# A change to a kernel

A Trainium2 kernel in raw Bass. Each change is traced through the code before it is run; then its result is given, and at the end why.

## The inputs

From the reference program:

~~~python
D_MODEL = 1024
BATCH = 1
SEQ = 512
DEPTH = 1
N_ATTN_HEADS = 8
HEAD_DIM = 64
ATTN_WIDTH = N_ATTN_HEADS * HEAD_DIM
POOL_WIDTH = D_MODEL - ATTN_WIDTH
POOL_WINDOWS = (2, 4, 8, 16)
N_POOL_GROUPS = len(POOL_WINDOWS)
POOL_GROUP = POOL_WIDTH // N_POOL_GROUPS
IN_WIDTH = 3 * ATTN_WIDTH + POOL_WIDTH
MOBA_BLOCK = 256
MOBA_TOPK = 3
QUERY_CHUNK = 32
D_FF = 4 * D_MODEL
EPS = 1e-6
N_MEM = 256
R_HEAD = 64
R_HEADS = D_MODEL // R_HEAD
R_WIDTH = R_HEADS * R_HEAD
R_LORA_W = 64
R_LORA_A = 64
R_LORA_G = 160
LNX_EPS = 64e-5
N_HEADS = 16
N_KV = 4
N_HG = N_HEADS // N_KV
CMP_BLOCK = 32
CMP_STRIDE = 16
CMP_HIDDEN = 256
SEL_BLOCK = 64
SEL_TOPK = 16
WINDOW = 512
Q_BLOCK = 32
FORCE_SCORE = 1e4
REL_BUCKETS = 32
REL_MAX_DIST = 128
CA_HEADS = 4
CA_HEAD_DIM = D_MODEL // CA_HEADS
D_FF_2 = 2816
CONV_W = 3
NORM_EPS = 1e-6
QK_EPS = 1e-6
RWKV_COLS = 3 * R_WIDTH + R_LORA_W + R_LORA_A + R_LORA_G
NSA_KV = N_KV * HEAD_DIM
GATE_COLS = 2 * D_MODEL
_drawn_inputs = setup_inputs
def setup_inputs(seed=0):
    out = dict(first_inputs(seed))
    for name, value in second_inputs(seed + 1).items():
        if name != "x":
            out[name + "_2"] = value
    return out
def setup_inputs(seed=0):
    import zlib
    import numpy as np
    out = dict(_drawn_inputs(seed))
    spreads = {}
    factors = {'norm_mix': 3.377,
     'pool_scale': 4.211,
     'norm_mlp': 2.721,
     'rel_bias_2': 195.312,
     'norm_mix_2': 4.297,
     'rwkv_w2_2': 4.836,
     'rwkv_a0_2': 4.141,
     'rwkv_kk_2': 44.296,
     'rwkv_ka_2': 5.61,
     'rwkv_lnx_w_2': 64.0,
     'rwkv_lnx_b_2': 64.0,
     'nsa_q_gain_2': 26.073,
     'nsa_k_gain_2': 26.021,
     'cmp_pe_k_2': 8.0,
     'cmp_pe_v_2': 26.664,
     'norm_cross_2': 8.0,
     'norm_mem_2': 8.0,
     'ca_q_gain_2': 8.0,
     'ca_k_gain_2': 8.0,
     'norm_ffn_2': 28.702,
     'ffn_conv_b_2': 38.498}
    for name, (base, spread) in spreads.items():
        noise = np.random.default_rng([zlib.crc32(name.encode()), seed]).standard_normal(out[name].shape)
        drawn = base * np.exp(spread * noise) if base else spread * noise
        out[name] = __import__('jax').numpy.asarray(drawn.astype(out[name].dtype))
    for name, factor in factors.items():
        out[name] = (out[name] * factor).astype(out[name].dtype)
    return out
~~~

## The kernel

This version passes the check below. Parts that the changes do not touch are left out, as marked.

~~~python
from contextlib import ExitStack
import concourse.bass as bass
import numpy as np
from concourse import mybir
F32 = mybir.dt.float32
F32R = mybir.dt.float32r
ACT = mybir.ActivationFunctionType
ALU = mybir.AluOpType
AX = mybir.AxisListType
P = 128
S = 512
D = 1024
DT_ = D // P
# ... lines 14 to 37 left out
def bucket_of(dist):
    n = np.maximum(dist, 0)
    nf = np.maximum(n, 1).astype(np.float32)
    large = 16 + (np.log(nf / 16) / np.log(128 / 16) * 16).astype(np.int32)
# ... lines 42 to 81 left out
def vec_columns():
    at = 0
    for name, n in (("norm_mix", 8), ("norm_mlp", 8), ("norm_final", 8), ("pool_scale", 4), ("norm_mix_2", 8),
                    ("mu", 27), ("w0", 8), ("a0", 8), ("k_k", 8), ("k_a", 8), ("r_k", 8), ("lnx_w", 8), ("lnx_b", 8),
                    ("norm_cross", 8), ("norm_mem", 8), ("norm_ffn", 8), ("conv", 3 * FT2), ("conv_b", FT2),
# ... lines 87 to 91 left out
class Core:
    def __init__(self, nc, ctx):
        self.nc, self.ctx = nc, ctx
        self.units = []
        self.split = []
        self.n_used = 0
        self.n_acc = 0
        self.n_aux = 0
        self.count = {}
        self.stages = []
# ... lines 102 to 125 left out
    def set_up(self):
# ... lines 127 to 139 left out
        self.square_ready = sem("square_ready")
        self.square_used = sem("square_used")
# ... lines 142 to 200 left out
    def split_product(self, pe, out, units, src, wait=False, m=P):
        at = 0
        for u in units:
# ... lines 204 to 207 left out
            for c in range(kc):
                if wait:
# ... lines 210 to 212 left out
            for c in range(kc):
                if wait:
# ... lines 215 to 226 left out
class Stage:
    def __init__(self, k):
        self.k = k
        k.stages.append(self)
    def sync(self, sp):
        pass
    def tensor(self, pe):
        pass
    def vector(self, dve):
        pass
    def scalar(self, act):
        pass
    def gpsimd(self, pool):
        pass
class InverseRoot:
    def __init__(self, k, t, n, eps, floor=False):
        self.k, self.t, self.n, self.eps, self.floor = k, t, n, eps, floor
        self.at = k.reserve("root", 1)
    def take_mean(self, dve):
        k = self.k
        k.wait_acc_full(dve, self.t)
        op = ALU.max if self.floor else ALU.add
        dve.tensor_scalar(k.root_in[:, 0:self.n], k.acc(self.t)[:, 0:self.n], self.eps, None, op).then_inc(
            k.acc_drained[self.t % NA], 1)
    def guess(self, act):
        k, n = self.k, self.n
        k.wait_acc_drained(act, self.t)
        k.after_act(act, act.activation(k.root_ln[:, 0:n], k.root_in[:, 0:n], ACT.Ln))
        act.activation(k.root_y[:, 0:n], k.root_ln[:, 0:n], ACT.Exp, scale=-0.5).then_inc(k.root_ready, 1)
    def refine(self, dve):
        k, n = self.k, self.n
        y, r, m = k.root_y[:, 0:n], k.root[:, 0:n], k.root_in[:, 0:n]
        dve.wait_ge(k.root_ready, self.at + 1)
        k.after_dve(dve, dve.tensor_tensor(r, y, y, ALU.mult))
        k.after_dve(dve, dve.scalar_tensor_tensor(r, r, -0.5, m, ALU.mult, ALU.mult))
# ... lines 262 to 270 stand in the diff
        self.sq0 = k.reserve("square", DT_)
        self.used0 = k.reserve("used", DT_ - 1)
# ... lines 273 to 285 stand in the diff
        pe.wait_ge(k.const_loaded, 16)
        k.open_acc(pe, self.t)
        if self.gradual:
            pe.wait_ge(k.square_used, self.used0 + DT_ - 1)
            pe.matmul(k.acc(self.t)[:, 0:self.n], k.const("ones"), k.square[:, 3, 0:self.n], start=True,
                      stop=True).then_inc(k.acc_full, 1)
            return
        for j in range(DT_):
            pe.wait_ge(k.square_ready, self.sq0 + j + 1)
            mm = pe.matmul(k.acc(self.t)[:, 0:self.n], k.const("ones"), k.square[:, j % 2, 0:self.n],
                           start=(j == 0), stop=(j == DT_ - 1))
            mm.then_inc(k.square_used if j < DT_ - 1 else k.acc_full, 1)
    def gpsimd(self, pool):
        k, total = self.k, self.k.square[:, 3, 0:self.n]
        for j in range(1, DT_ if self.gradual else 1):
            pool.wait_ge(k.square_ready, self.sq0 + j + 1)
            if j > 1:
                pool.wait_ge(k.square_used, self.used0 + j - 1)
            pool.tensor_tensor(total, k.square[:, 0, 0:self.n] if j == 1 else total, k.square[:, j % 2, 0:self.n],
                               ALU.add).then_inc(k.square_used, 1)
    def vector(self, dve):
        k = self.k
        self.root.take_mean(dve)
        dve.wait_ge(k.vec_loaded, 16)
        r = self.root.refine(dve)
        for j in range(DT_):
            dve.scalar_tensor_tensor(self.dst[:, j, :], self.src[:, j, :], k.vec(self.gain, j), r,
                                     ALU.mult, ALU.mult).then_inc(k.xn_ready, 1)
class Project(Stage):
    def __init__(self, k, outs, src, wait_src, drains, groups=(8,), kind="features", m=P, n=S):
        super().__init__(k)
        self.src, self.wait_src, self.drains, self.groups, self.kind, self.m, self.n = (
            src, wait_src, drains, groups, kind, m, n)
        self.outs = outs
        self.ts, self.us = [], []
        for _ in range(outs):
            t = k.take_acc()
            self.ts.append(t)
            self.us.append([k.take_unit(t, kc * m) for kc in groups])
# ... lines 325 to 351 left out
    def run(self, eng, name):
        for t, drain in zip(self.ts, self.drains):
# ... lines 354 to 362 left out
    def __init__(self, k, name, src, hi, lo, wait_src, alone=False):
        super().__init__(k)
        self.alone = alone
        self.src, self.hi, self.lo, self.wait_src = src, hi, lo, wait_src
        self.tiles = src.shape[1]
        self.hi_ready = k.sem(f"{name}_hi_ready")
        self.lo_ready = [k.sem(f"{name}_lo_even_ready"), k.sem(f"{name}_lo_odd_ready")]
# ... lines 370 to 382 left out
        for j in range(0, self.tiles, 1 if self.alone else 2):
            self.rest(pool, j)
    def vector(self, dve):
        for j in range(1, self.tiles, 2):
            if not self.alone:
                self.rest(dve, j)
class SplitStage(Stage):
    def __init__(self, k, after):
        super().__init__(k)
        self.ts, self.us = [], []
        self.begun, self.then = after is not None, None
        if after is not None:
            after.then = self
    def take(self, n=UNIT, groups=1):
        t = self.k.take_acc()
        self.ts.append(t)
        sizes = [n] if groups == 1 else [kc * P for kc in groups]
        self.us.append([self.k.take_split(t, size, last=(i == len(sizes) - 1)) for i, size in enumerate(sizes)])
        return t
    def tensor(self, pe):
        pass
    def convert_first(self, eng, convert):
        if not self.begun:
            for u in self.us[0]:
                convert(eng, u)
    def convert_next(self, eng, convert, i):
        for u in self.us[i + 1] if i + 1 < len(self.us) else self.then.us[0] if self.then else []:
            convert(eng, u)
class Begin(SplitStage):
    def __init__(self, k):
        super().__init__(k, None)
    def vector(self, dve):
        self.convert_next(dve, self.k.convert_lo, -1)
    def scalar(self, act):
        self.convert_next(act, self.k.convert_hi, -1)
# ... lines 418 to 424 stand in the diff
        k = self.k
        for i, t in enumerate(self.ts):
            k.open_acc(pe, t)
            k.split_product(pe, k.acc(t), self.us[i], self.src, self.wait and i == 0)
    def run(self, eng, name, convert):
        self.convert_first(eng, convert)
        for i, t in enumerate(self.ts):
# ... lines 432 to 437 stand in the diff
        self.run(act, "scalar", self.k.convert_hi)
def copy_out(k, dst, scale=1.0, m=P, n=S):
    def scalar(act, t):
        k.wait_acc_full(act, t)
        act.activation(dst, k.acc(t)[0:m, 0:n], ACT.Copy, scale=scale).then_inc(k.acc_drained[t % NA], 1)
    return {"scalar": scalar}
def copy_tokens(k, dst, m, blocks=NT):
    def scalar(act, t):
        k.wait_acc_full(act, t)
        src = k.acc(t)[:, 0:blocks * m].rearrange("p (b m) -> p b m", m=m)
        act.activation(dst, src, ACT.Copy).then_inc(k.acc_drained[t % NA], 1)
    return {"scalar": scalar}
def scale_out(k, dst, gain):
    def scalar(act, t):
        k.wait_acc_full(act, t)
        act.activation(dst, k.acc(t), ACT.Copy, scale=gain).then_inc(k.acc_drained[t % NA], 1)
    return {"scalar": scalar}
def add_residual(k, x):
    def vector(dve, t):
        k.wait_acc_full(dve, t)
        dve.tensor_tensor(x, x, k.acc(t), ALU.add).then_inc(k.acc_drained[t % NA], 1)
    return {"vector": vector}
class Hidden:
    def __init__(self, k, hi, lo, tmp):
        self.k, self.hi, self.lo, self.tmp = k, hi, lo, tmp
        self.relu_ready = k.sem("mlp_relu_ready")
        self.hi_ready = k.sem("mlp_hi_ready")
        self.squared = k.sem("mlp_squared")
        self.lo_ready = k.sem("mlp_lo_ready")
    def drain(self, n):
        k = self.k
        relu, square = self.tmp[:, n % 2, :], self.tmp[:, 2 + n % 2, :]
        hi, lo = self.hi[n // 8 % 2][:, n % 8, :], self.lo[n // 8 % 2][:, n % 8, :]
        def scalar(act, t):
# ... lines 472 to 476 left out
            act.activation(hi, relu, ACT.Square).then_inc(self.hi_ready, 1)
        def vector(dve, t):
            k.wait_acc_drained(dve, t)
            dve.tensor_tensor(square, relu, relu, ALU.mult).then_inc(self.squared, 1)
            dve.wait_ge(self.squared, n + 1)
            dve.wait_ge(self.hi_ready, n + 1)
            dve.tensor_tensor(lo, square, hi.bitcast(F32), ALU.subtract).then_inc(self.lo_ready, 1)
# ... lines 484 to 486 left out
class HiddenGroup:
    def __init__(self, hidden, g):
        self.hidden, self.first = hidden, 8 * g
        self.hi, self.lo = hidden.hi[g % 2], hidden.lo[g % 2]
        self.drains = [hidden.drain(8 * g + i) for i in range(8)]
# ... lines 492 to 495 left out
class Load(Stage):
    def __init__(self, k, x, consts, vecs, weights):
        super().__init__(k)
        self.x, self.consts, self.vecs, self.w = x, consts, vecs, weights
    def sync(self, sp):
# ... lines 501 to 504 left out
        for g, n, _, _ in k.units:
            if g >= RING:
                _, _, acc, split = k.units[g - RING]
                if split is None:
# ... lines 509 to 513 left out
    def __init__(self, k, u, sums, mixed, cat, u_ts):
        super().__init__(k)
        self.u, self.sums, self.mixed, self.cat, self.u_ts = u, sums, mixed, cat, u_ts
        self.ts = [k.take_acc() for _ in range(4)]
        self.g = k.take_unit(self.ts[-1], 4 * P)
        self.mixed_ready = k.sem("pool_mixed_ready")
# ... lines 520 to 557 left out
    def __init__(self, q, keys, values, table, lo, gate=None, compressed=None, last=True, ready=()):
        self.q, self.keys, self.values, self.table, self.lo = q, keys, values, table, lo
        self.gate, self.compressed, self.last, self.ready = gate, compressed, last, ready
# ... lines 561 to 563 left out
class Attention(Stage):
    def __init__(self, k, name, heads, dst, buf):
        super().__init__(k)
        self.heads, self.dst, self.b = heads, dst, buf
        self.aux0 = k.n_aux
        sem = lambda s: k.sem(f"{name}_{s}")
        self.s_full = sem("scores_full")
        self.s_drained = sem("scores_drained")
        self.max_ready = sem("max_ready")
        self.p_ready = sem("probs_ready")
        self.scaled = sem("probs_scaled")
        self.t_full = sem("probs_t_full")
        self.t_drained = sem("probs_t_drained")
        self.pv_done = sem("values_done")
        self.t_at, self.pair, self.pv_at = [], [], []
        t = v = 0
        fresh = True
        for h in heads:
            self.t_at.append(t)
            t += 3 if h.compressed is None else 4
            if fresh and h.lo == 0:
                acc = k.take_acc()
            h.first = fresh
            fresh = h.last
            self.pair.append(acc)
            h.closes = h.last and h.lo == HD
            self.pv_at.append(v)
            v += 0 if h.closes else 1
# ... lines 592 to 596 left out
    def scores(self, pe, u):
        k, h = self.k, self.heads[u]
        for wait in h.ready:
            wait(pe)
# ... lines 601 to 618 left out
    def probs_t(self, pe, u):
# ... lines 620 to 622 left out
        for part, blocks in enumerate(((0,), (1,), (2, 3))):
            out = self.open_t(pe, self.t_at[u] + (h.compressed is not None) + part)
# ... lines 625 to 629 left out
    def values(self, pe, u):
# ... lines 631 to 637 left out
        if h.compressed is not None:
# ... lines 639 to 641 left out
        for j in range(NT):
            if j < 3:
                pe.wait_ge(self.t_drained, t + j + 1)
            mm = pe.matmul(out[:, j * P:S], h.values(j), pt[:, COL[j]:COL[j] + S - j * P],
                           start=(h.first and h.compressed is None and j == 0), stop=(h.last and j == NT - 1))
        mm.then_inc(k.acc_full if h.closes else self.pv_done, 1)
    def tensor(self, pe):
# ... lines 649 to 653 left out
        for u in range(n):
# ... lines 655 to 658 left out
            if self.heads[u].compressed is not None:
# ... lines 660 to 675 left out
    def scale(self, dve, u):
# ... lines 677 to 680 left out
        if h.gate is not None:
# ... lines 682 to 718 left out
    def move_t(self, act, u, part):
        k = self.k
        c = self.heads[u].compressed is not None
# ... lines 722 to 733 left out
    def scalar(self, act):
        n = len(self.heads)
        self.exps(act, 0)
        for u in range(n):
            if u + 1 < n:
                self.exps(act, u + 1)
            if self.heads[u].compressed is not None:
# ... lines 741 to 744 left out
    def __init__(self, k, q, keys, table, gates, mx, wait_q, waits):
        super().__init__(k)
        self.q, self.keys, self.table, self.gates, self.mx, self.wait_q, self.waits = (
            q, keys, table, gates, mx, wait_q, waits)
        self.ts = [k.take_acc() for _ in range(4)]
        self.shifted = k.sem("compressed_shifted")
        self.p_ready = k.sem("compressed_probs")
        self.done = k.sem("compressed_scaled")
# ... lines 753 to 799 left out
class ProjectNorm(Stage):
    def __init__(self, k, outs, src, wait_src, raw, dst, gain, mean, span=1, n=S, eps=EPS):
        super().__init__(k)
        self.outs, self.src, self.wait_src, self.raw, self.dst, self.gain, self.mean, self.span, self.n = (
            outs, src, wait_src, raw, dst, gain, mean, span, n)
        self.ts, self.us, self.mt, self.roots = [], [], [], []
        for i in range(outs + 1):
            if i < outs:
                t = k.take_acc()
                self.ts.append(t)
                self.us.append(k.take_unit(t))
            if i >= 1 and i % span == 0:
                self.mt.append(k.take_acc())
                self.roots.append(InverseRoot(k, self.mt[-1], n, eps))
        self.sq0 = k.reserve("square", outs)
        self.ready0 = k.reserve("xn", outs)
    def wait_dst(self, eng, i):
        eng.wait_ge(self.k.xn_ready, self.ready0 + i + 1)
    def tensor(self, pe):
        k = self.k
        for i in range(self.outs + 1):
# ... lines 821 to 829 left out
            if i >= 1 and i % self.span == 0:
                t = self.mt[i // self.span - 1]
                k.open_acc(pe, t)
                for r in range(self.span):
                    j = i - self.span + r
                    pe.wait_ge(k.square_ready, self.sq0 + j + 1)
                    mm = pe.matmul(k.acc(t)[:, 0:self.n], k.const(self.mean), k.square[:, j % 4, 0:self.n],
                                   start=(r == 0), stop=(r == self.span - 1))
                mm.then_inc(k.acc_full, 1)
    def scalar(self, act):
        k = self.k
        for i in range(self.outs + 1):
            if i < self.outs:
# ... lines 843 to 847 left out
                act.activation(k.square[:, i % 4, 0:self.n], k.acc(t)[:, 0:self.n], ACT.Square).then_inc(
                    k.square_ready, 1)
                act.wait_ge(k.square_ready, self.sq0 + i + 1)
# ... lines 851 to 853 left out
    def vector(self, dve):
        k = self.k
        for a, root in enumerate(self.roots):
            root.take_mean(dve)
            r = root.refine(dve)
            for i in range(a * self.span, (a + 1) * self.span):
                dve.scalar_tensor_tensor(self.dst(i), self.raw(i), self.gain(i), r, ALU.mult, ALU.mult).then_inc(
# ... lines 861 to 863 left out
    def __init__(self, k, rows, wide, comp):
        self.k = k
        self.rows, self.wide, self.comp = rows, wide, comp
        self.cleared = k.sem("wide_table_cleared")
        self.hi_moved = k.sem("table_hi_moved")
        self.banks = []
        for c0 in range(S // 2, S, 16):
            self.banks.append((wide[:, :, c0:c0 + 16], [OH_OFF + (S - P) - c for c in range(c0, c0 + 16)]))
        for i in range(NT):
            for c0, c1 in ((0, 16), (16, NCMP)):
                self.banks.append((comp[:, :, i * NCMP + c0:i * NCMP + c1],
                                   [OH_OFF - 31 + P * i - 16 * c for c in range(c0, c1)]))
        self.ts = []
# ... lines 877 to 894 left out
        for n, t, dst, starts in self.share(i):
# ... lines 896 to 899 left out
        for _, t, dst, starts in self.share(i):
# ... lines 901 to 904 left out
class SplitProjectNorm(SplitStage):
    def __init__(self, k, outs, src, raw, dst, gain, mean, span=1, after=None, tables=None):
        super().__init__(k, after)
        self.tables = tables
        self.outs, self.src, self.raw, self.dst, self.gain, self.mean, self.span = outs, src, raw, dst, gain, mean, span
        self.mt, self.roots = [], []
        for i in range(outs + 1):
            if i < outs:
                self.take()
                if tables:
                    tables.take()
            if i >= 1 and i % span == 0:
                self.mt.append(k.take_acc())
                self.roots.append(InverseRoot(k, self.mt[-1], S, EPS))
        self.sq0 = k.reserve("square", outs)
        self.ready0 = k.reserve("xn", outs)
    def wait_dst(self, eng, i):
        eng.wait_ge(self.k.xn_ready, self.ready0 + i + 1)
    def tensor(self, pe):
        k = self.k
        for i in range(self.outs + 1):
            if i < self.outs:
                k.open_acc(pe, self.ts[i])
                k.split_product(pe, k.acc(self.ts[i]), self.us[i], self.src, wait=(i == 0))
                if self.tables:
                    self.tables.tensor(pe, i)
            if i >= 1 and i % self.span == 0:
                t = self.mt[i // self.span - 1]
                k.open_acc(pe, t)
                for r in range(self.span):
                    j = i - self.span + r
                    pe.wait_ge(k.square_ready, self.sq0 + j + 1)
                    mm = pe.matmul(k.acc(t), k.const(self.mean), k.square[:, j % 4, :], start=(r == 0),
                                   stop=(r == self.span - 1))
                mm.then_inc(k.acc_full, 1)
    def scalar(self, act):
        k = self.k
        self.convert_first(act, k.convert_hi)
        for i in range(self.outs + 1):
            if i < self.outs:
# ... lines 945 to 950 left out
                act.activation(k.square[:, i % 4, :], k.acc(t), ACT.Square).then_inc(k.square_ready, 1)
                act.wait_ge(k.square_ready, self.sq0 + i + 1)
# ... lines 953 to 957 left out
    def vector(self, dve):
        k = self.k
        self.convert_first(dve, k.convert_lo)
        for i in range(self.outs + 1):
# ... lines 962 to 965 left out
            if i >= 1 and i % self.span == 0:
# ... lines 967 to 969 left out
                for j in range(i - self.span, i):
                    dve.scalar_tensor_tensor(self.dst(j), self.raw(j), self.gain(j), r, ALU.mult, ALU.mult).then_inc(
                        k.xn_ready, 1)
class TableRows(Stage):
    def __init__(self, k, rel, rel_last, bucket, tab, hot_in, hot, rows, wait_free):
        super().__init__(k)
        self.rel, self.rel_last, self.bucket, self.tab, self.hot_in, self.hot, self.rows, self.wait_free = (
            rel, rel_last, bucket, tab, hot_in, hot, rows, wait_free)
        self.loaded = k.sem("rel_bias_loaded")
        self.loaded2 = k.sem("rel_last_loaded")
        self.hot_loaded = k.sem("one_hot_loaded")
        self.tab_ready = k.sem("bias_rows_ready")
        self.hi_ready = k.sem("bias_rows_hi_ready")
        self.ready = k.sem("table_operands_ready")
# ... lines 984 to 1003 left out
class Compress(Stage):
    def __init__(self, k, src, swapped, raw_ready, staged, raw, tmp, hid, keys_raw, keys, values):
        super().__init__(k)
        self.src, self.swapped, self.raw_ready, self.staged = src, swapped, raw_ready, staged
        self.raw, self.tmp, self.hid = raw, tmp, hid
        self.keys_raw, self.keys, self.values = keys_raw, keys, values
        self.swap_done = [k.sem(f"halves_swapped_{n}") for n in "kv"]
        self.staged_ready = k.sem("blocks_ready")
        self.tanh_in = k.sem("gelu_inner_ready")
        self.tanh_out = k.sem("gelu_tanh_ready")
        self.hid_ready = k.sem("hidden_ready")
        self.ht, self.hu = [], []
        for _ in range(2):
            self.ht.append(k.take_acc())
            self.hu.append([k.take_unit(self.ht[-1]) for _ in range(4)])
        self.tt = [k.take_acc() for _ in range(2)]
        self.kt, self.mt, self.vt = k.take_acc(), k.take_acc(), k.take_acc()
        self.u2 = k.take_unit(self.vt, 384)
        self.root = InverseRoot(k, self.mt, 124, EPS)
        self.sq0 = k.reserve("square", 1)
        self.ready0 = k.reserve("xn", 1)
# ... lines 1025 to 1065 left out
    def scalar(self, act):
# ... lines 1067 to 1080 left out
        act.activation(k.square[:, 0, 0:124], k.acc(self.kt)[:, 0:124], ACT.Square).then_inc(k.square_ready, 1)
        act.wait_ge(k.square_ready, self.sq0 + 1)
# ... lines 1083 to 1090 left out
    def tensor(self, pe):
# ... lines 1092 to 1118 left out
        pe.wait_ge(k.square_ready, self.sq0 + 1)
        pe.matmul(k.acc(self.mt)[:, 0:124], k.const("head_mean"), k.square[:, 0, 0:124], start=True,
# ... lines 1121 to 1130 left out
    def __init__(self, k, src, dst, waits):
        super().__init__(k)
        self.src, self.dst, self.waits = src, dst, waits
        self.done = k.sem("keys_spread")
# ... lines 1135 to 1144 left out
class Gates(Stage):
    def __init__(self, k, g, wait):
        super().__init__(k)
        self.g, self.wait = g, wait
        self.ready = k.sem("gates_ready")
    def vector(self, dve):
        self.wait(dve)
        dve.tensor_scalar(row(self.g), row(self.g), 0.5, 0.5, ALU.mult, ALU.add).then_inc(self.ready, 1)
        dve.wait_ge(self.ready, 1)
class Gated(SplitStage):
    def __init__(self, k, y, xn, merged, tanh, first, wait_merged=None, after=None):
        super().__init__(k, after)
        self.y, self.xn, self.merged, self.tanh, self.first, self.wait_merged = y, xn, merged, tanh, first, wait_merged
        for _ in range(2 * DT_):
            self.take()
        self.gt, self.bt = self.ts[0::2], self.ts[1::2]
    def tensor(self, pe):
        k = self.k
        for i, t in enumerate(self.ts):
            k.open_acc(pe, t)
            k.split_product(pe, k.acc(t), self.us[i], (self.xn, self.y)[i % 2], wait=(i < 2))
# ... lines 1166 to 1194 left out
class RwkvInputs(SplitStage):
    ORDER = 27
    def __init__(self, k, xn, rkv, zwa, zg, shift, before, after=None):
        super().__init__(k, after)
        self.xn, self.rkv, self.zwa, self.zg, self.shift, self.before = xn, rkv, zwa, zg, shift, before
        self.m = [P] * 26 + [32]
        for m in self.m:
            self.take(DT_ * m)
        self.padded = k.sem("shift_padded")
        self.done = k.sem("shifted")
        self.zg_ready = k.sem("zg_ready")
        self.zwa_ready = k.sem("zwa_ready")
# ... lines 1207 to 1212 left out
    def tensor(self, pe):
        k = self.k
        for i, m in enumerate(self.m):
            t = self.ts[i]
            k.open_acc(pe, t)
            k.split_product(pe, k.acc(t)[0:m, :], self.us[i], self.xn, wait=(i == 0), m=m)
# ... lines 1219 to 1248 left out
class RwkvPrepare(Stage):
    def __init__(self, k, inp, aa, bb, end, tmp, bonus_out, before):
        super().__init__(k)
        self.before = before
# ... lines 1253 to 1263 left out
        self.sq0 = k.reserve("square", 8)
# ... lines 1265 to 1279 left out
    def tensor(self, pe):
# ... lines 1281 to 1284 left out
        for p in range(9):
            if p < 8:
# ... lines 1287 to 1293 left out
                pe.wait_ge(k.square_ready, self.sq0 + p + 1)
                pe.matmul(k.acc(self.nt[p]), k.const("head_sum"), k.square[:, p % 4, :], start=True,
# ... lines 1296 to 1301 left out
    def scalar(self, act):
        k = self.k
        act.wait_ge(self.halved, 1)
        for p in range(9):
            if p < 8:
# ... lines 1307 to 1316 left out
                act.activation(k.square[:, p % 4, :], tm["kk"], ACT.Square).then_inc(k.square_ready, 1)
# ... lines 1318 to 1350 left out
        dve.tensor_tensor(tm["before"], tm["sum"], tm["decay"], ALU.subtract).then_inc(self.prev_ready, 1)
# ... lines 1352 to 1385 left out
class RwkvScan(Stage):
    STEPS = ("x", "b_ra0", "b_ra1", "an", "d2", "d2t", "bn", "d4", "d2_dm0", "d2_dm1", "d8", "m2", "kn", "m3", "vn",
             "mn", "g", "k_ra0", "k_ra1", "m4", "mn2", "g2", "m5", "q", "wt", "u", "sa", "y", "z")
    def __init__(self, k, prep, buf, ra):
        super().__init__(k)
        self.prep, self.buf, self.ra = prep, buf, ra
        self.t = [{s: k.take_aux() for s in self.STEPS} for _ in range(NCH)]
        self.state_cleared = k.sem("scan_state_cleared")
        self.state_ready = k.sem("scan_state_ready")
    def chunk(self, ap, c):
        return ap[:, :, c * CH:(c + 1) * CH]
    def tensor(self, pe):
# ... lines 1398 to 1405 left out
        def product(t, *terms):
            k.open_aux(pe, t)
            out = k.aux(t).rearrange("p (a b) -> p a b", b=CH)
            for p in range(8):
                for e in range(2):
                    for i, (lhs, rhs) in enumerate(terms):
                        right = ident[e * HD:(e + 1) * HD, :] if rhs is None else cut(rhs, p, e)
                        if rhs is None and e == 0:
# ... lines 1414 to 1574 left out
class RwkvOutput(Stage):
    def __init__(self, k, scan, zg, zg_ready, y, bonus, bonus_in, bonus_saved, var, guess, root):
        super().__init__(k)
        self.scan, self.zg, self.zg_ready, self.y, self.bonus, self.bonus_in, self.bonus_saved = (
            scan, zg, zg_ready, y, bonus, bonus_in, bonus_saved)
        self.var, self.guess, self.root = var, guess, root
        self.mt, self.vt = [], []
        for p in range(9):
            if p < 8:
                self.mt.append(k.take_acc())
            if p:
                self.vt.append(k.take_acc())
        self.gt = [k.take_acc() for _ in range(8)]
        self.us = [k.take_unit(self.gt[-1]), k.take_unit(self.gt[-1])]
        self.sq0 = k.reserve("square", 8)
        self.bonus_loaded = k.sem("bonus_loaded")
        self.guess_ready = k.sem("rwkv_guess_ready")
        self.var_ready = k.sem("rwkv_var_ready")
# ... lines 1593 to 1597 left out
    def tensor(self, pe):
        k = self.k
        self.scan.wait_y(pe)
        for p in range(9):
# ... lines 1602 to 1605 left out
            if p:
                k.open_acc(pe, self.vt[p - 1])
                pe.wait_ge(k.square_ready, self.sq0 + p)
                pe.matmul(k.acc(self.vt[p - 1]), k.const("head_mean"), k.square[:, (p - 1) % 4, :], start=True,
# ... lines 1610 to 1617 left out
    def scalar(self, act):
        k = self.k
        for p in range(8):
# ... lines 1621 to 1623 left out
            act.activation(k.square[:, p % 4, :], self.y[:, p, :], ACT.Square).then_inc(k.square_ready, 1)
# ... lines 1625 to 1661 left out
    def __init__(self, k, q, keys, values, out, buf, waits):
        super().__init__(k)
        self.q, self.keys, self.values, self.out, self.buf, self.waits = q, keys, values, out, buf, waits
        self.st, self.tt, self.ot = [], [], []
        for _ in range(4):
            self.st.append([k.take_acc(), k.take_acc()])
            self.tt.append([k.take_acc(), k.take_acc()])
            self.ot.append([k.take_acc(), k.take_acc()])
        self.max_ready = k.sem("cross_max_ready")
        self.p_ready = k.sem("cross_probs_ready")
        self.d_ready = k.sem("cross_diag_ready")
# ... lines 1673 to 1734 left out
class ConvFfn(SplitStage):
    def __init__(self, k, xs, hi, lo, abuf, t0, t1, out, before, after=None):
        super().__init__(k, after)
        self.xs, self.hi, self.lo, self.abuf, self.t0, self.t1, self.out, self.before = (
            xs, hi, lo, abuf, t0, t1, out, before)
        for _ in range(2 * FT2):
            self.take()
        self.at, self.bt = self.ts[0::2], self.ts[1::2]
        self.padded = k.sem("conv_padded")
        self.conv_ready = k.sem("conv_ready")
        self.tanh_ready = k.sem("silu_tanh_ready")
        self.hi_ready = k.sem("ffn_hi_ready")
        self.lo_ready = k.sem("ffn_lo_ready")
# ... lines 1748 to 1751 left out
    def tensor(self, pe):
        k = self.k
        for i, t in enumerate(self.ts):
            k.open_acc(pe, t)
            k.split_product(pe, k.acc(t), self.us[i], self.xs, wait=(i == 0))
# ... lines 1757 to 1806 left out
    def __init__(self, k, name, dst, src, waits):
        super().__init__(k)
        self.dst, self.src, self.waits = dst, src, waits
        self.done = k.sem(name)
# ... lines 1811 to 1817 left out
    def __init__(self, k, table):
        super().__init__(k)
        self.table = table
        self.ready = k.sem("alibi_ready")
# ... lines 1822 to 1828 left out
    def __init__(self, k, out, wait_x):
        super().__init__(k)
        self.out, self.wait_x = out, wait_x
        self.stored = k.sem("out_stored")
# ... lines 1833 to 1838 left out
    def __init__(self, view, p, pt, ct, small):
        self.p, self.pt = view(p, [3, TRI_N]), view(pt, [2, TRI_N])
        self.ct = view(ct, [S], parts=NCMP)
        self.max, self.negmax, self.sum = (view(small + 12 * i, [3, NT]) for i in range(3))
        self.inv = view(small + 36, [6, NT])
class CrossBuffers:
    def __init__(self, view, at):
        self.p = view(at, [NT * N_MEM])
        self.pt = view(at + 1024, [2 * S])
        self.diag = view(at + 2048, [NT, P])
        self.max, self.negmax, self.sum, self.inv = (view(at + 2560 + 4 * i, [1, NT]) for i in range(4))
def build(nc, x, consts, vecs, weights, bucket, rel, rel_last, mem, out):
    with ExitStack() as ctx:
# ... lines 1852 to 1861 left out
        k.square = k.sb("square", [P, 4, S])
# ... lines 1863 to 1889 left out
        def drained(stage):
            return lambda eng, j: k.wait_acc_drained(eng, stage.ts[j])
# ... lines 1892 to 1894 left out
        cat = view(free, [DT_, S])
        qk = view(12288, [8, S])
        v1 = view(16384, [NT, S])
        u1 = view(18432, [4, 16 + S])
        sums = view(20544, [2, 16 + S])
        mixed = view(21600, [4, S])
        alibi = view(23648, [H1, S])
        buf1 = Buffers(view, 27744, 31584, 34144, 34656)
        begin1 = Begin(k)
        xn32 = view(31840, [DT_, S])
        n1 = Norm(k, k.x, xn32, "norm_mix", lambda eng, j: eng.wait_ge(k.x_loaded, 16))
        xs1 = SplitTiles(k, "first_input", xn32, view_r("first_input_hi", 4096, [DT_, S]),
                         view_r("first_input_lo", 27744, [DT_, S]), n1.wait_dst)
        pq = SplitProject(k, 8, xs1, [copy_out(k, qk[:, i, :], 0.125 if i < 4 else 1.0) for i in range(8)],
                          after=begin1)
        al = Alibi(k, alibi)
        pu = SplitProject(k, 4, xs1, [copy_out(k, u1[:, i, 16:16 + S]) for i in range(4)], wait=False, after=pq)
        pv = Project(k, 4, tiles(xn32), n1.wait_dst,
                     [copy_tokens(k, v1[:, :, i * P:(i + 1) * P], P) for i in range(4)], kind="tokens")
        pool = Pool(k, u1, sums, mixed, cat, pu.ts)
        heads = []
        for h in range(H1):
            lo, p = HD * (h % 2), h // 2
            ready = [lambda pe, p=p: k.wait_acc_drained(pe, pq.ts[p]),
                     lambda pe, p=p: k.wait_acc_drained(pe, pq.ts[4 + p]),
                     lambda pe, p=p: k.wait_acc_drained(pe, pv.ts[p])]
            if h == 0:
                ready.append(lambda pe: pe.wait_ge(al.ready, H1))
            heads.append(Head(qk[lo:lo + HD, p, :], qk[lo:lo + HD, 4 + p, :],
                              lambda j, h=h: v1[:, j, h * HD:(h + 1) * HD], alibi[:, h, :], lo, ready=ready))
        begin_out = Begin(k)
        at1 = Attention(k, "moba", heads, lambda u: cat[:, u // 2, :], buf1)
        def wait_cat(pe, c):
            k.wait_acc_drained(pe, at1.pair[2 * c] if c < 4 else pool.ts[c - 4])
        cats = SplitTiles(k, "mixed", cat, view_r("mixed_hi", 4096, [DT_, S]), view_r("mixed_lo", 18432, [DT_, S]),
# ... lines 1930 to 1936 stand in the diff
        hidden = [hid.group(g) for g in range(4)]
        up, down = [SplitProject(k, 8, xs, hidden[0].drains, after=po)], []
        for g in range(1, 5):
            last = down[-1] if down else up[-1]
            if g < 4:
                last = SplitProject(k, 8, xs, hidden[g].drains, wait=False, after=last)
# ... lines 1943 to 1949 stand in the diff
        zwa, zg, end = view(28672, [S]), view(29184, [2, S]), view(30208, [DT_, NCH])
        tail = 30272
        shift = view(tail + 6000, [3, 1 + S])
        xs4 = SplitTiles(k, "mixer_input", xn, view_r("mixer_input_hi", 24576, [DT_, S]), view_r("mixer_input_lo", 20480, [DT_, S]), n4.wait_dst)
        inp = RwkvInputs(k, xs4, (rr, kk, vv), zwa, zg, shift, lambda e: n4.wait_dst(e, 7), after=pd)
        names = ("decay", "a", "kk", "sum", "before", "p", "inv", "mix", "rkk", "bonus")
        tmp = {n: view(2 * S * i if i < 4 else tail + 2 * S * (i - 4), [2, S]) for i, n in enumerate(names)}
        tmp["w0h"], tmp["a0h"] = view(tail + 12 * S, [8]), view(tail + 12 * S + 8, [8])
        prep = RwkvPrepare(k, inp, aa, bb, end, tmp, bonus_dram, save_x.wait_done)
        names = ("an", "bn", "kn", "vn", "d", "dt", "x32", "x64", "d2t", "m0", "m1", "akt", "rbt", "rkt",
                 "d2", "d4", "d4t", "d8", "mn", "wt", "sa", "z")
        sbuf = {n: view(tail + S * i if i < 14 else S * (i - 14), [DT_, CH]) for i, n in enumerate(names)}
        sbuf["q"], sbuf["u"], sbuf["g"] = sbuf["d8"], sbuf["d4t"], sbuf["d2t"]
        sbuf["d2t_m0"] = view(tail + S * 8, [2, DT_, CH])
        ra = arena[:, 8192:8192 + 2 * 12288].rearrange("p (s n) -> p s n", s=2)
        scan = RwkvScan(k, prep, sbuf, ra)
        begin_gated = Begin(k)
        xs6 = SplitTiles(k, "gate_input", xn, view_r("gate_input_hi", 0, [DT_, S]),
                         view_r("gate_input_lo", 24576, [DT_, S]),
                         lambda e, j: scan.wait_end(e), alone=True)
        outp = RwkvOutput(k, scan, zg, inp.zg_ready, rr, vv, bonus_dram, prep.bonus_saved, aa, kk,
                          view(30272, [DT_, S]))
        merged = aa
        tanh = view(34944, [2, S])
        tab, hot_in = view(36100, [3, HQ], parts=BUCKETS + 1), view(36200, [1024], parts=BUCKETS + 1)
        table_rows = TableRows(k, rel, rel_last, bucket, tab, hot_in, hot, rows,
                               lambda e: k.wait_aux_drained(e, scan.t[NCH - 1]["z"]))
        ys = SplitTiles(k, "rwkv_y", rr, view_r("rwkv_y_hi", 12288, [DT_, S]), view_r("rwkv_y_lo", 30272, [DT_, S]),
                        outp.wait_out)
        br = Gated(k, ys, xs6, merged, tanh, first=True, after=begin_gated)
        wide = view(8192, [HQ, S])
        q2 = view(16384, [DT_, S])
        kd = [view(24576 + 2048 * i, [NKV, S]) for i in range(2)]
        vs = [view(28672 + 1024 * i, [NT, 256]) for i in range(2)]
# ... lines 1984 to 2030 left out
                    gt = gate[:, :, 3 * h + 1 + b:3 * h + 2 + b].rearrange("p a b -> p (a b)")
                    heads.append(Head(q2[hf, pair, :], kd[b][hf, g, :],
                                      lambda j, b=b, g=g: vs[b][:, j, g * HD:(g + 1) * HD], wide[:, h, :], lo,
                                      gate=gt, compressed=(comp[:, h, :], values[:, slot, :]) if b == 0 else None,
                                      last=(b == 1), ready=ready if b == 0 else ()))
        begin_gated2 = Begin(k)
        at2 = Attention(k, "nsa", heads, lambda u: q2[:, u // 4, :], buf2)
        xs7 = SplitTiles(k, "gate2_input", xn, view_r("gate2_input_hi", 8192, [DT_, S]),
                         view_r("gate2_input_lo", 12288, [DT_, S]), lambda e, j: k.wait_acc_drained(e, at2.pair[-1]))
        ys2 = SplitTiles(k, "nsa_y", q2, view_r("nsa_y_hi", 24576, [DT_, S]), view_r("nsa_y_lo", 28672, [DT_, S]),
                         lambda e, j: k.wait_acc_drained(e, at2.pair[-1]))
        bn = Gated(k, ys2, xs7, merged, tanh, first=False,
                   wait_merged=lambda e: [k.wait_acc_drained(e, t) for t in br.bt], after=begin_gated2)
        ms = SplitTiles(k, "merged", merged, view_r("merged_hi", 16384, [DT_, S]), view_r("merged_lo", 4096, [DT_, S]),
                        lambda e, c: e.wait_ge(k.merged_ready, c + 1))
        load_x = Move(k, "x_back", k.x, x_dram, [save_x.wait_done, lambda e: k.wait_acc_drained(e, at2.pair[-1])])
        def add_half(i):
            def vector(dve, t):
                if i == 0:
                    load_x.wait_done(dve)
                k.wait_acc_full(dve, t)
                dve.scalar_tensor_tensor(k.x[:, i, :], k.acc(t), 0.5, k.x[:, i, :], ALU.mult, ALU.add).then_inc(
                    k.acc_drained[t % NA], 1)
            return {"vector": vector}
        pm = SplitProject(k, 8, ms, [add_half(i) for i in range(8)], after=bn)
        mem_t = view(32768, [DT_, N_MEM])
        load_mem = Move(k, "mem_loaded", mem_t, mem, [lambda e: k.wait_acc_drained(e, at2.pair[-1])])
        nm = Norm(k, mem_t, mem_t, "norm_mem", lambda e, j: load_mem.wait_done(e), n=N_MEM)
        q3, k3 = view(12288, [DT_, S]), view(16384, [DT_, N_MEM])
        v3, o3 = view(18432, [2, D]), view(24576, [DT_, S])
        pk = ProjectNorm(k, 8, tiles(mem_t), nm.wait_dst, tiles(k3), tiles(k3),
                         lambda i: k.vec("ca_k_gain", i % 2), "ones256", span=2, n=N_MEM)
        pv3 = Project(k, 8, tiles(mem_t), nm.wait_dst,
                      [copy_tokens(k, v3[:, :, i * P:(i + 1) * P], P, blocks=2) for i in range(8)], kind="tokens",
# ... lines 2065 to 2071 stand in the diff
                               after=begin_cross)
        buf3 = CrossBuffers(view, 28672)
        ca = CrossAttention(k, q3, k3, v3, o3, buf3,
                            [lambda pe: pk.wait_dst(pe, 7), lambda pe: pq3.wait_dst(pe, 7),
                             lambda pe: [k.wait_acc_drained(pe, t) for t in pv3.ts]])
        os3 = SplitTiles(k, "cross_out", o3, view_r("cross_out_hi", 8192, [DT_, S]),
# ... lines 2078 to 2084 stand in the diff
        pf = SplitProject(k, 8, ff, [add_residual(k, k.x[:, i, :]) for i in range(8)], groups=(8, 8, 6), after=ff)
        Store(k, out, drained(pf))
        def scaled_gain(dve):
            dve.tensor_scalar(gain8[:, :], k.vec("q_gain"), 0.125, None, ALU.mult).then_inc(gain_ready, 1)
            dve.wait_ge(gain_ready, 1)
        stages = k.stages
        block = ctx.enter_context(nc.Block())
        @block.sync
        def _(sp):
            for s in stages:
                s.sync(sp)
        @block.tensor
        def _(pe):
            for s in stages:
                s.tensor(pe)
        @block.vector
        def _(dve):
            dve.wait_ge(k.vec_loaded, 16)
            scaled_gain(dve)
            for s in stages:
                s.vector(dve)
        @block.scalar
        def _(act):
            for s in stages:
                s.scalar(act)
        @block.gpsimd
        def _(pool_engine):
            for s in stages:
                s.gpsimd(pool_engine)
        return [u[1] for u in k.units]
def tiled(w, m=P):
    kt = w.shape[0] // P
    return [w[:, i:i + m].reshape(kt, P, -1).transpose(1, 0, 2).reshape(P, -1) for i in range(0, w.shape[1], m)]
def cut_units(tile, sizes):
# ... lines 2119 to 2165 left out
def vectors(a):
# ... lines 2167 to 2172 left out
    parts = {
        "norm_mix": a["norm_mix"], "norm_mlp": a["norm_mlp"], "norm_final": a["norm_final"],
        "pool_scale": a["pool_scale"], "norm_mix_2": a["norm_mix_2"], "mu": a["rwkv_mu_2"], "w0": a["rwkv_w0_2"],
        "a0": a["rwkv_a0_2"], "k_k": a["rwkv_kk_2"], "k_a": a["rwkv_ka_2"], "r_k": a["rwkv_rk_2"],
        "lnx_w": a["rwkv_lnx_w_2"], "lnx_b": a["rwkv_lnx_b_2"], "norm_cross": a["norm_cross_2"],
        "norm_mem": a["norm_mem_2"], "norm_ffn": a["norm_ffn_2"], "conv": a["ffn_conv_2"], "conv_b": a["ffn_conv_b_2"],
# ... lines 2179 to 2206 left out
~~~

## The check

Each version is built for the chip and then run in the instruction-level simulator with its race detector on. The run must end, and the outputs must be finite and agree with the reference within bounds. A version can fail by a data race, a semaphore race, a deadlock, NaN or inf, wrong values, a read of memory that it has not written, or a refusal by the build. The simulator fills memory that was never written with NaN and refuses most reads of bytes that still belong to an earlier tile.

## Change 1, to the kernel above

~~~diff
--- before.py
+++ after.py
@@ -262,9 +262,11 @@
         k.after_dve(dve, dve.scalar_tensor_tensor(r, r, 1.5, y, ALU.add, ALU.mult))
         return r
 class Norm(Stage):
-    def __init__(self, k, src, dst, gain, wait_src, n=S, gradual=False):
+    def __init__(self, k, src, dst, gain, wait_src, n=S, source=None):
         super().__init__(k)
-        self.gradual = gradual
+        self.gradual = source is not None
+        if self.gradual:
+            source.norm = self
         self.src, self.dst, self.gain, self.wait_src, self.n = src, dst, gain, wait_src, n
         self.t = k.take_acc()
         self.root = InverseRoot(k, self.t, n, EPS)
@@ -273,13 +275,15 @@
         self.ready0 = k.reserve("xn", DT_)
     def wait_dst(self, pe, j):
         pe.wait_ge(self.k.xn_ready, self.ready0 + j + 1)
+    def square_tile(self, act, j):
+        k = self.k
+        self.wait_src(act, j)
+        if j >= 2:
+            act.wait_ge(k.square_used, self.used0 + (max(1, j - 2) if self.gradual else j - 1))
+        act.activation(k.square[:, j % 2, 0:self.n], self.src[:, j, :], ACT.Square).then_inc(k.square_ready, 1)
     def scalar(self, act):
-        k = self.k
-        for j in range(DT_):
-            self.wait_src(act, j)
-            if j >= 2:
-                act.wait_ge(k.square_used, self.used0 + (max(1, j - 2) if self.gradual else j - 1))
-            act.activation(k.square[:, j % 2, 0:self.n], self.src[:, j, :], ACT.Square).then_inc(k.square_ready, 1)
+        for j in range(DT_ - 1 if self.gradual else 0, DT_):
+            self.square_tile(act, j)
         self.root.guess(act)
     def tensor(self, pe):
         k = self.k
@@ -418,7 +422,7 @@
 class SplitProject(SplitStage):
     def __init__(self, k, outs, src, drains, groups=1, wait=True, after=None):
         super().__init__(k, after)
-        self.src, self.drains, self.wait = src, drains, wait
+        self.src, self.drains, self.wait, self.norm = src, drains, wait, None
         for _ in range(outs):
             self.take(groups=groups)
     def tensor(self, pe):
@@ -432,6 +436,8 @@
             self.convert_next(eng, convert, i)
             if name in self.drains[i]:
                 self.drains[i][name](eng, t)
+            if name == "scalar" and self.norm is not None and i:
+                self.norm.square_tile(eng, i - 1)
     def vector(self, dve):
         self.run(dve, "vector", self.k.convert_lo)
     def scalar(self, act):
@@ -1930,7 +1936,7 @@
                           wait_cat)
         po = SplitProject(k, 8, cats, [add_residual(k, k.x[:, i, :]) for i in range(8)], after=begin_out)
         xn32 = view(28672, [DT_, S])
-        n2 = Norm(k, k.x, xn32, "norm_mlp", drained(po), gradual=True)
+        n2 = Norm(k, k.x, xn32, "norm_mlp", drained(po), source=po)
         xs = SplitTiles(k, "mlp_input", xn32, view_r("mlp_input_hi", 4096, [DT_, S]), view_r("mlp_input_lo", 24576, [DT_, S]), n2.wait_dst)
         hid = Hidden(k, [view_r(f"mlp_hi{i}", 8192 + 8192 * i, [8, S]) for i in range(2)],
                      [view_r(f"mlp_lo{i}", 12288 + 8192 * i, [8, S]) for i in range(2)], view(32768, [4, S]))
@@ -1943,7 +1949,7 @@
                 up.append(last)
             down.append(SplitProject(k, 8, hidden[g - 1], [add_residual(k, k.x[:, i, :]) for i in range(8)], after=last))
         pd = down[-1]
-        n3 = Norm(k, k.x, k.x, "norm_final", drained(pd), gradual=True)
+        n3 = Norm(k, k.x, k.x, "norm_final", drained(pd), source=pd)
         n4 = Norm(k, k.x, xn, "norm_mix_2", n3.wait_dst)
         save_x = Move(k, "x_saved", x_dram, k.x, [lambda e: n4.wait_dst(e, 7)])
         rr, kk, vv, aa, bb = (view(free + 4096 * i, [DT_, S]) for i in range(5))
@@ -2065,7 +2071,7 @@
                       n=N_MEM)
         xn32 = view(8192, [DT_, S])
         begin_cross = Begin(k)
-        nx = Norm(k, k.x, xn32, "norm_cross", drained(pm), gradual=True)
+        nx = Norm(k, k.x, xn32, "norm_cross", drained(pm))
         xs8 = SplitTiles(k, "cross_input", xn32, view_r("cross_input_hi", 28672, [DT_, S]),
                          view_r("cross_input_lo", 20480, [DT_, S]), nx.wait_dst)
         pq3 = SplitProjectNorm(k, 8, xs8, tiles(q3), tiles(q3), lambda i: k.vec("ca_q_gain", i % 2), "ones256", span=2,
@@ -2078,7 +2084,7 @@
                          view_r("cross_out_lo", 4096, [DT_, S]), ca.wait_out)
         pco = SplitProject(k, 8, os3, [add_residual(k, k.x[:, i, :]) for i in range(8)], after=pq3)
         xn32 = view(30720, [DT_, S])
-        nf = Norm(k, k.x, xn32, "norm_ffn", drained(pco), gradual=True)
+        nf = Norm(k, k.x, xn32, "norm_ffn", drained(pco), source=pco)
         xs5 = SplitTiles(k, "ffn_input", xn32, view_r("ffn_input_hi", 4096, [DT_, S]), view_r("ffn_input_lo", 8192, [DT_, S]), nf.wait_dst)
         ff = ConvFfn(k, xs5, view_r("ffn_hi", 12288, [FT2, S]), view_r("ffn_lo", 23552, [FT2, S]), view(34816, [2, 2 + S]),
                      k.square[:, 0:2], view(35844, [2, S]), k.square[:, 2:4], lambda e: nf.wait_dst(e, 7), after=pco)
~~~

### Trace

1. The diff, hunk by hunk.
 - `Norm.__init__`: `gradual` becomes `source`. `self.gradual` is true when a source is given, and `source.norm = self` is set.
 - `Norm.scalar`: the body moves into `square_tile(act, j)`. A gradual norm's own stage issues only j = 7, then `guess`. It touches `k.square` slots 0 and 1, `square_ready` and `square_used`.
 - `SplitProject.__init__`: adds `self.norm = None`.
 - `SplitProject.run`: on "scalar", for i ≥ 1, issues `square_tile(eng, i - 1)` after the drain.
 - n2 takes source `po`; n3 takes `pd`; nf takes `pco`.
 - nx loses `gradual=True` and becomes a plain norm: PE does the summing, the pool does nothing.

2. Coverage of the tiles. `po`, `pd` and `pco` have 8 outs. In `run`, i = 0 issues none, i = 1 issues tile 0, i = 4 issues tile 3, and i = 7 issues tile 6. The norm stage has `range(DT_ - 1, DT_)`, which is tile 7. That gives 8 squares, each once, in order 0..7, matching the 8 reserved on "square".

3. Is `source.norm` set before `run` executes? Stages are constructed first. The engine bodies run in `nc.Block()` afterwards, and `self.norm = None` is set in the constructor of `po`, before n2 exists. The attribute is in place.

4. Does the early issue disturb the numbering of `square_ready`? `sq0` follows construction order, so no other reservation may stand between source and norm. `po` is followed by `xn32 = view(...)` and n2. `pd = down[-1]` is followed by n3. `pco` is followed by a view and nf. `SplitProject` reserves nothing. ACT's order of increments therefore equals the reserved order. For `pm` the case differs: `load_x`, `load_mem`, nm, pk and pv3 stand between it and nx. nm reserves 8 squares and pk 8 more, so early squares there would have miscounted. The diff gives nx no source, so its squares stay in its own stage.

5. Are the slot waits of the gradual norms right? Pool step j = 1 reads slots 0 and 1 and brings `square_used` to used0+1.
 - j = 2 writes slot 0 and waits for used0+1: tile 0 has been read.
 - j = 3 writes slot 1 and waits for max(1, 1) = 1: tile 1 was read in the same pool step.
 - j = 4 writes slot 0 over tile 2, read by pool step 2, count 2. The wait is for 2.
 - j = 7 writes slot 1 over tile 5, pool step 5, count 5. The wait is for 5.
 All of this holds where ACT issues the squares inside the source stage, with no other reservation between source and norm.

6. Can ACT's wait inside `run` close a cycle? Take i = 1 in `pd`. ACT has done `convert_next` for i = 0 and 1, so hi for outputs 1 and 2 is issued. It then waits for the drain of `pd.ts[0]`. DVE drains ts[0] in its own iteration 0, after `convert_next(…, 0)`, which makes lo for output 1. The hi part of that output was issued by ACT earlier. PE's product 0 needs hi and lo of output 0, both issued before. At i = 7 ACT has issued the conversion for the following stage before it waits on ts[6]; DVE reaches that drain with lo of output 7, whose hi came at i = 6. No step needs an ACT instruction that stands behind the wait. The internals of `convert_hi` and `convert_lo` are left out, but their units always precede the wait.

7. Can the pool be held before it reaches the norm's adds? For j ≥ 2 ACT now waits inside the source stage for pool increments placed in the norm's stage. `SplitProject` has no `gpsimd`, so the pool goes straight from earlier work to the norm. For n2, the earlier work is `cats.rest` and before. For n3 it is the xs work and perhaps the hidden drains, whose up stages precede `pd` on ACT. For nf it is `os3` and before. None of these comes from ACT after the source stage starts. The pool then waits for `sq0 + 2`, which needs tiles 0 and 1, and those need no pool increment. At j = 2 ACT needs count 1, which those two tiles supply. No deadlock is visible.

8. Is k.x read while being written? `add_residual` writes `x[:, i, :]` on DVE and increments `acc_drained[t % NA]`. `square_tile(i - 1)` waits through `drained(source)` on that very accumulator for tile i-1. DVE may at that time write tile i or later, a disjoint slice. `pd` is the last down projection, so x is final there. n3's in-place result is written only after `refine`, which follows all 8 squares through the mean.

9. Who still reads slots 0 and 1 when the early tiles 0 and 1 are written without a slot wait? Before n2 the printed user is n1, whose mean matmuls finished before its xn and hence before `po`. Before n3 it is n2; its mean matmul waited for all 7 pool adds. Before nf it is pq3 with `j % 4`; its means were needed by `ca`, hence by `pco` product 0. A drained ts[0] carries that chain. Pool's first write of slot 3 follows `sq0 + 2`, the same chain.

10. nx as a plain norm. `tensor` goes through 8 matmuls: j = 0..6 increment `square_used`, which is 7, equal to `reserve("used", DT_ - 1)`; j = 7 increments `acc_full`. ACT at j = 2 waits used0+1 (slot 0 read by matmul 0), and at j = 7 waits used0+6 (matmul 5). `gpsimd` has `range(1, 1)`, so it is empty. start is at j = 0 and stop at j = 7, in one accumulator. Slots 0 and 1 were last read by pk's means, which pk's ACT side presumably awaited for its root; nx as gradual wrote them at the same place without a wait too. PE's position after pv3 depends on ACT squares that need `pm`'s drains, long done, and from j = 2 nx's own earlier matmuls. The operands are those of n1.

11. Can `square_used` be met by mixed increments? nm and nx count on PE, nf then on the pool. Pool's first nf add needs nf squares, which depend on nx's result and so on nx matmul 7; the Trainium skill's TensorE page states that matmuls complete in program order, so nx's 7 increments are all in. From n3's pool to n4's PE, n3's matmul waited for the seventh. The counter stays monotonic with ordered phases.

12. Numerics: nx sums the eight tiles in PSUM rather than on the pool first. The difference is fp32 rounding, and n1, n4 and nm use the same form.

13. Weighing. The riskiest new access is ACT's early read of `k.x[:, i - 1, :]` with its write into slots 0 and 1 during the source stage. `self.wait_src(act, j)` and the `square_used` wait close it, and the adjacency of source and norm keeps the counts right. No fault stands; the remaining doubt lies in the left-out conversion and ring lines. The forecast is a pass.

Verdict before the run: it passes the check (chance of passing: 90 in 100).

### Result

The version passed the check.

## Why change 1 passed

A near version deadlocked:

~~~text
DeadlockException: Deadlock detected!
simulate(): machine quiescent with 50 timeline(s) still parked — deadlock:
  core 0 I-11602: parked on SemWait { wait: SyncWait { sync_type: semaphore, id: 115, ant_name: Some("w_lo_ready"), wait_mode: sem_ge_imm, wait_value: Some(157), wait_reg: None }, receive_overhead_ns: 29 }
  core 0 I-1
~~~

From that version to this one:

~~~diff
--- before.py
+++ after.py
@@ -2072,5 +2072,5 @@
         xn32 = view(8192, [DT_, S])
         begin_cross = Begin(k)
-        nx = Norm(k, k.x, xn32, "norm_cross", drained(pm), source=pm)
+        nx = Norm(k, k.x, xn32, "norm_cross", drained(pm))
         xs8 = SplitTiles(k, "cross_input", xn32, view_r("cross_input_hi", 28672, [DT_, S]),
                          view_r("cross_input_lo", 20480, [DT_, S]), nx.wait_dst)
~~~

The change could most easily break on the engine queue. `self.norm.square_tile(eng, i - 1)` puts a norm's squares, with their `square_used` waits, inside an earlier stage on ACT. That is safe only if no other user of those counters stands between source and norm. `po`/n2, `pd`/n3 and `pco`/nf have none.

For `pm` and nx there is one: nm is built between them. It reserves 7 counts of "used", so nx's `used0` includes them. With `source=pm`, ACT at i = 3 in `pm` would run `square_tile(2)` and wait for `used0 + 1`. nm's 7 increments come from PE matmuls that need nm's squares, which ACT issues only after `pm`. That is a cycle.

The line that prevents it is `nx = Norm(k, k.x, xn32, "norm_cross", drained(pm))`, the only line that differs from the deadlocked version. The message names a wait for `w_lo_ready` at 157. Likely that is PE short of a converted unit, a later victim of the stuck ACT; the printed part does not show ACT's wait. The rule, that a wait must not stand on an in-order queue ahead of the work that satisfies it, comes from the code's stage order. The Trainium skill's TensorE page states that ScalarE's queue is strict FIFO.

On a chip. No chip run of this version is shown, and a pass in the simulator leaves that open.

The trace in hindsight. Step 4 decided it, by checking what stands between each source and its norm, with steps 6 and 7 closing the cycles for the three remaining pairs. One detail of step 4 is false: "`load_x`, `load_mem`, nm, pk and pv3 stand between". `load_x` is constructed before `pm`; between stand `load_mem`, nm, pk, pv3 and `begin_cross`. Step 4 names a miscount of squares for `pm`, but does not reach the `square_used` wait that would block ACT. Step 6 left the bodies of the conversions unseen, step 7 the hidden drains, and step 10 guessed with "presumably". The pass settles these doubts for the simulator only.

To carry over. When a norm's squares are moved into an earlier stage, check that no stage built between the two reserves the same counters, because a base that includes that stage's increments makes the early wait block the engine that must feed them.
